# A change to a kernel

A Trainium2 kernel in Tile. Each change is traced through the code before it is run; then its result is given, and at the end why.

## The inputs

From the reference program:

~~~python
D_MODEL = 1024
BATCH = 1
SEQ = 1024
DEPTH = 1
D_MIX = D_MODEL
N_MIXERS = 4
GROUP_W = D_MIX // N_MIXERS
HEAD_DIM = 64
N_HEADS_GROUP = GROUP_W // HEAD_DIM
QK_SCALE = HEAD_DIM ** -0.5
POOL_WINDOWS = (2, 4, 8, 16)
POOL_CH = GROUP_W // len(POOL_WINDOWS)
MAX_WINDOW = 16
RWKV_DECAY_LORA = 64
RWKV_A_LORA = 64
RWKV_GATE_LORA = 128
RWKV_COLS = 3 * GROUP_W + RWKV_DECAY_LORA + RWKV_A_LORA + RWKV_GATE_LORA
RWKV_GN_EPS = 64e-5
GLA_GATE_LORA = 16
GLA_GATE_TAU = 16.0
GLA_COLS = 4 * GROUP_W + GLA_GATE_LORA
CHUNK = 64
D_IN = GROUP_W + 4 * GROUP_W + RWKV_COLS + GLA_COLS
D_FF = 2816
NORM_EPS = 1e-6
GATE_FLOOR = 1e-30
kernel_name = 'hymba_style_pool_hgrn2_rwkv7_gla_macaron'
_drawn_inputs = setup_inputs
def setup_inputs(seed: int = 0) -> dict:
    key = jax.random.key(seed)
    ks = jax.random.split(key, 32)
    f32 = jnp.float32
    L, D, G = DEPTH, D_MODEL, GROUP_W
    def dense(k, shape, fan_in):
        return jax.random.normal(k, shape, f32) * fan_in ** -0.5
    def gain(k, shape):
        return 1.0 + 0.1 * jax.random.normal(k, shape, f32)
    def small(k, shape, s):
        return s * jax.random.normal(k, shape, f32)
    return {
        'x': jax.random.normal(ks[0], (BATCH, SEQ, D), f32),
        'norm_ffn1': gain(ks[1], (L, D)),
        'ffn1_w_in': dense(ks[2], (L, D, 2 * D_FF), D),
        'ffn1_w_out': dense(ks[3], (L, D_FF, D), D_FF),
        'norm_mix': gain(ks[4], (L, D)),
        'w_in': dense(ks[5], (L, D, D_IN), D),
        'w_out': dense(ks[6], (L, D_MIX, D), D_MIX),
        'pool_w': dense(ks[7], (L, len(POOL_WINDOWS), POOL_CH, POOL_CH), POOL_CH),
        'pool_b': small(ks[8], (L, G), 0.01),
        'pool_scale': gain(ks[9], (L, G)),
        'hgrn_lb_logits': small(ks[10], (L, G), 0.5),
        'hgrn_norm': gain(ks[11], (L, G)),
        'rwkv_mu': jax.random.uniform(ks[12], (L, RWKV_COLS), f32),
        'rwkv_w0': jax.random.uniform(ks[13], (L, G), f32, -4.0, 0.0),
        'rwkv_w2': dense(ks[14], (L, RWKV_DECAY_LORA, G), RWKV_DECAY_LORA),
        'rwkv_a0': small(ks[15], (L, G), 0.5),
        'rwkv_a2': dense(ks[16], (L, RWKV_A_LORA, G), RWKV_A_LORA),
        'rwkv_g2': dense(ks[17], (L, RWKV_GATE_LORA, G), RWKV_GATE_LORA),
        'rwkv_k_k': 0.85 + small(ks[18], (L, G), 0.1),
        'rwkv_k_a': gain(ks[19], (L, G)),
        'rwkv_r_k': small(ks[20], (L, G), 0.1),
        'rwkv_ln_w': gain(ks[21], (L, G)),
        'rwkv_ln_b': small(ks[22], (L, G), 0.01),
        'gla_w2': dense(ks[23], (L, GLA_GATE_LORA, G), GLA_GATE_LORA),
        'gla_b': small(ks[24], (L, G), 0.5),
        'gla_norm': gain(ks[25], (L, G)),
        'norm_ffn2': gain(ks[26], (L, D)),
        'ffn2_w_in': dense(ks[27], (L, D, 2 * D_FF), D),
        'ffn2_w_out': dense(ks[28], (L, D_FF, D), D_FF),
        'norm_final': gain(ks[29], (D,)),
    }
def setup_inputs(seed=0):
    import zlib
    import numpy as np
    out = dict(_drawn_inputs(seed))
    spreads = {}
    factors = {'pool_b': 8.0, 'rwkv_w2': 2.848, 'rwkv_k_k': 29.744, 'rwkv_ln_b': 26.139}
    for name, (base, spread) in spreads.items():
        noise = np.random.default_rng([zlib.crc32(name.encode()), seed]).standard_normal(out[name].shape)
        drawn = base * np.exp(spread * noise) if base else spread * noise
        out[name] = __import__('jax').numpy.asarray(drawn.astype(out[name].dtype))
    for name, factor in factors.items():
        out[name] = (out[name] * factor).astype(out[name].dtype)
    return out
~~~

## The kernel

This version passes the check below. Parts that the changes do not touch are left out, as marked.

~~~python
import numpy as np
import concourse.bass as bass
import concourse.tile as tile
from concourse import mybir
from concourse.masks import make_identity
F32 = mybir.dt.float32
F32R = mybir.dt.float32r
U32 = mybir.dt.uint32
AF = mybir.ActivationFunctionType
ALU = mybir.AluOpType
AX = mybir.AxisListType
PSUM = bass.MemoryType.PSUM
DRAM = bass.MemoryType.DRAM
P = 128
D = 1024
T = 1024
H = 512
KT = D // P
# ... lines 19 to 23 left out
LAT = dict(vt=2.0, prep=12.0, score=1.0, inv=24.0, ga=0.6, m0=1.0, m1=1.0, m2=1.0, m3=1.0, m4=1.0, m5=1.0,
           ch1=0.6, ch2=0.6, ch3=0.6, gn=9.0, gn2=0.5, z=1.2, lv=0.9, kt=0.8, gs=2.5, go=6.0, pool=6.0)
RC = float(np.exp(-0.5))
C_HQ, C_HF, C_HI, C_HG = 256, 512, 768, 1024
C_RR, C_RK, C_RV, C_XW, C_XG = 1280, 1536, 1792, 2048, 2176
C_GQ, C_GK, C_GV, C_GG, C_GA = 2304, 2560, 2816, 3072, 3328
# ... lines 30 to 46 left out
    for tl in range(2):
# ... lines 48 to 54 left out
        self.tc, self.nc, self.on, self.last, self.clk = tc, tc.nc, False, None, 0.0
# ... lines 56 to 64 left out
    def matmul(self, out, lhsT, rhs, **kw):
        n = 1
        for d in out.shape[1:]:
            n *= d
        return self._add(self.nc.tensor.matmul(out, lhsT=lhsT, rhs=rhs, **kw),
                         n * 0.42e-3 if rhs.dtype == F32R else max(n * 1.68e-3, 0.04))
# ... lines 71 to 75 left out
class Thread:
    def __init__(self, gen, ready=0.0):
        self.gen, self.ready, self.need = gen, ready, ()
class Trunk:
    def __init__(self, tc, ctx, A, out):
        self.tc, self.nc, self.A, self.out = tc, tc.nc, A, out
        self.ctx = ctx
        nc = self.nc
        self.te = PE(tc)
        self.cp = ctx.enter_context(tc.tile_pool(name="const", bufs=1))
        self.wp = ctx.enter_context(tc.tile_pool(name="weights", bufs=2))
        self.xp = ctx.enter_context(tc.tile_pool(name="acts", bufs=16))
        self.mm = self.pg = self.px = ctx.enter_context(tc.tile_pool(name="ps", bufs=2, space=PSUM))
        self.flip = 0
        self.dp = ctx.enter_context(tc.tile_pool(name="dram", bufs=1, space=DRAM))
# ... lines 91 to 104 left out
    def wload(self, src, nk, c, splits=2):
        nc = self.nc
        raw = self.wp.tile([P, 1088], F32, name="wraw")
        rv = raw[:, :nk * c].rearrange("p (k c) -> p k c", c=c)
        for ap, off, n in src:
            nc.sync.dma_start(rv[:, :, off:off + (n or c)], ap)
        step = nk // splits
        res = []
        for s in range(splits):
            hi = self.wp.tile([P, 544], F32R, name="whi", bufs=4)
            lo = self.wp.tile([P, 544], F32R, name="wlo", bufs=4)
            sl = slice(s * step * c, (s + 1) * step * c)
            n = step * c
            nc.scalar.copy(hi[:, :n], raw[:, sl])
            nc.vector.tensor_tensor(lo[:, :n], raw[:, sl], hi[:, :n].bitcast(F32), op=ALU.subtract)
            for j in range(step):
                res.append((hi[:, j * c:(j + 1) * c], lo[:, j * c:(j + 1) * c]))
        return res
    def bank(self):
        self.flip ^= 1
        return self.mm.tile([P, H], F32, name="mm" if self.flip else "pg")
    def acc3(self, out, pairs):
        for _ in self.steps3(out, pairs):
            pass
    def steps3(self, out, pairs):
        te = self.te
        n = len(pairs)
        for i, ((ah, al), (bh, bl)) in enumerate(pairs):
            te.matmul(out, lhsT=ah, rhs=bh, start=i == 0, stop=False)
            te.matmul(out, lhsT=ah, rhs=bl, start=False, stop=False)
            te.matmul(out, lhsT=al, rhs=bh, start=False, stop=i == n - 1)
# ... lines 136 to 143 stand in the diff
        else:
            nc.scalar.activation(hi, src, AF.Identity, scale=scale)
            nc.vector.scalar_tensor_tensor(lo, src, scale, hi.bitcast(F32), op0=ALU.mult, op1=ALU.subtract)
# ... lines 147 to 152 stand in the diff
        tr = self
        class Pairs(dict):
            def __missing__(d, key):
                k, h = key
                t = tr.rtile() if len(d) < 21 else tr.gtile()
                d[k & ~1, h] = t[:, 0:H]
                d[k | 1, h] = t[:, H:2 * H]
                d["t", k // 2, h] = t
                return d[key]
        return Pairs()
    def sumsq_add(self, wk, h, x):
        nc = self.nc
        if self.sq[h] is None:
            self.sq[h] = wk.tile([P, H], F32, name="sqacc", bufs=2)
            nc.scalar.activation(self.sq[h], x, AF.Square)
# ... lines 168 to 171 left out
    def rstd(self, h):
        nc = self.nc
        ps = self.px.tile([P, H], F32, name="px")
# ... lines 175 to 177 left out
        tok = self.cp.tile([P, 4], F32, name="rstok", bufs=2)
# ... lines 179 to 186 left out
        self.sq[h] = None
# ... lines 188 to 192 left out
        self.sq = [None, None]
# ... lines 194 to 205 left out
    def prep(self, wk, g, h):
# ... lines 207 to 209 left out
        self.xs = [[None, None] for _ in range(KT)]
        self.rs, self.rt = [None, None], [None, None]
# ... lines 212 to 216 left out
    def ffn_in(self, wk, w_in, f):
        nc = self.nc
        wv = w_in.rearrange("(k p) f -> p k f", p=P)
# ... lines 220 to 229 left out
        for h in range(2):
# ... lines 231 to 236 left out
            hi = wk.tile([P, H], F32R, name="hh", bufs=self.hb)
            lo = wk.tile([P, H], F32R, name="hl", bufs=self.hb)
# ... lines 239 to 243 left out
    def ffn1(self, wk, w_in, w_out):
        nc = self.nc
        wo = w_out.rearrange("(f p) d -> p f d", p=P)
        for b0, nb in self.BLOCKS:
# ... lines 248 to 262 left out
            else:
                ws = [self.wload([(wo[:, b0:b0 + nb, n * P:(n + 4) * P], 0, None)], nb, 512) for n in (0, 4)]
# ... lines 265 to 321 left out
    def run(self, mix=True):
        A, tc, nc = self.A, self.tc, self.nc
        with tc.tile_pool(name="ld", bufs=2) as wk:
            self.load_x(wk)
        with tc.tile_pool(name="f1", bufs=2) as wk:
# ... lines 327 to 333 left out
        with tc.tile_pool(name="f2", bufs=2) as wk:
            self.gf = wk.tile([P, D], F32, name="gf", bufs=1)
            nc.scalar.dma_start(self.gf, A["norm_final"].broadcast_to([P, D]))
            self.hb = 8
            self.norm(wk, "g2")
            self.ffn2(wk, A["ffn2_w_in"][0], A["ffn2_w_out"][0])
    def mixers(self):
        tc = self.tc
        with tc.tile_pool(name="mc", bufs=1) as mc, tc.tile_pool(name="mx", bufs=2) as mx, \
                tc.tile_pool(name="po", bufs=1, space=PSUM) as po, \
                tc.tile_pool(name="py", bufs=1, space=PSUM) as py:
# ... lines 345 to 367 stand in the diff
        r = next(t.gen, self)
        if r is self:
            self.threads.remove(t)
        elif isinstance(r, list):
            t.need, t.ready = r, te.clk
        else:
            t.need, t.ready = (), te.clk + r
    def spawn(self, gen, us):
        self.threads.append(Thread(gen, self.te.clk + us))
    def dense_stream(self):
        jobs = self.jobs
        w = jobs[0][0]()
        for i, (_, body) in enumerate(jobs):
            nw = jobs[i + 1][0]() if i + 1 < len(jobs) else None
            yield from body(w)
            w = nw
    def plan(self):
        nc, v, mx = self.nc, self.v, self.mx
        on = {}
# ... lines 387 to 390 left out
                s = mx.tile([P, 528], F32, name="raw", bufs=2)[:, :H]
# ... lines 392 to 395 left out
            s = mx.tile([P, 528], F32, name="raw", bufs=2)[:, :H]
# ... lines 397 to 407 left out
        def tok(key, c0, ga=None, hs=(0, 1)):
            return [(lambda: self.wtok(c0, ga), lambda w: self.dense_tok(w, key, ga, hs))]
        def wa(hs):
            return mixed(("wa",), C_XW, 6, act(AF.Tanh, slice(0, 64)), hs)
        def xg(hs):
            return mixed(("xg",), C_XG, 7, act(AF.Sigmoid), hs)
        def rkv(pr, hs):
            return (mixed(("k", pr), C_RK + pr * P, 2 + pr, None, hs) + mixed(("r", pr), C_RR + pr * P, pr, None, hs)
                    + mixed(("v", pr), C_RV + pr * P, 4 + pr, None, hs))
        def gqk(pr, hs):
            return plain(("gq", pr), C_GQ + pr * P, None, hs) + plain(("gk", pr), C_GK + pr * P, None, hs)
        def gg(pr, hs):
            return plain(("gg", pr), C_GG + pr * P, gla_gate(pr), hs)
        def hgrn(pr, hs):
            return (plain(("hf", pr), C_HF + pr * P, act(AF.Sigmoid), hs)
# ... lines 423 to 434 stand in the diff
        self.rmask = mc.tile([P, P + 33], F32, name="rmask")
        nc.gpsimd.dma_start(self.rmask[:, 0:P], A["cst"][:, 0:P])
        nc.gpsimd.dma_start(self.rmask[:, P:P + 33], A["cst"][:, P + ng:P + ng + 33])
        self.invc = self.rmask[:, P:P + 32]
        self.odd16 = self.rmask[:, P + 32:P + 33]
# ... lines 440 to 445 stand in the diff
        nc.gpsimd.memset(self.Sb, 0.0)
        self.sel = mc.tile([P, 2], F32, name="sel")
# ... lines 448 to 454 stand in the diff
        nc.gpsimd.dma_start(self.w2a2[0:64], A["rwkv_w2"][0])
        nc.gpsimd.dma_start(self.w2a2[64:128], A["rwkv_a2"][0])
        self.g2 = mc.tile([P, 256], F32, name="g2")
        nc.gpsimd.dma_start(self.g2, A["rwkv_g2"][0])
        self.glaw = mc.tile([16, 256], F32, name="glaw")
        nc.gpsimd.dma_start(self.glaw, A["gla_w2"][0])
        self.lnw = mc.tile([P, 256], F32, name="lnw")
        nc.gpsimd.dma_start(self.lnw, A["rwkv_ln_w"].broadcast_to([P, 256]))
        self.pw = mc.tile([P, 2, P], F32, name="pw")
        nc.gpsimd.memset(self.pw, 0.0)
        for g in range(4):
            q = g % 2
            nc.gpsimd.dma_start(self.pw[q * 64:q * 64 + 64, g // 2, q * 64:q * 64 + 64], A["pool_w"][0, g])
        self.omu = mc.tile([P, 8], F32, name="omu")
        nc.vector.tensor_scalar(self.omu, self.v["mu"], -1.0, 1.0, op0=ALU.mult, op1=ALU.add)
        self.oka = mc.tile([P, 2], F32, name="oka")
        nc.vector.tensor_scalar(self.oka, self.v["k_a"], -1.0, 1.0, op0=ALU.mult, op1=ALU.add)
# ... lines 472 to 490 left out
        self.xd = {}
# ... lines 492 to 496 left out
    def stile(self):
        return self.mx.tile([P, H], F32, name="st", bufs=3)
    def ttile(self):
        return self.mx.tile([P, 528], F32, name="t", bufs=6)
# ... lines 501 to 503 left out
        self.pd[key] = d
        self.stored[key] = self.te.clk
    def fetch(self, tag, *key, bufs=4):
        t = self.mx.tile([P, H], F32, name=tag, bufs=bufs)
        self.nc.sync.dma_start(t, self.pd[key])
        return t
    def landed(self, *keys):
        return max(max(self.stored[k] for k in keys) + 8.0 - self.te.clk, 4.0)
    def wcols(self, c0):
        wv = self.A["w_in"][0].rearrange("(k p) f -> p k f", p=P)
        return self.wload([(wv[:, :, c0:c0 + P], 0, P)], KT, P)
    def wtok(self, c0, ga):
        wv = self.A["w_in"][0].rearrange("(k p) f -> p k f", p=P)
        n = 256 + (16 if ga is not None else 0)
        w = []
        for kh in range(2):
            ks = slice(kh * 4, kh * 4 + 4)
            src = [(wv[:, ks, c0:c0 + 256], 0, 256)]
# ... lines 522 to 525 left out
    def dense(self, w, h):
        ps = self.mm.tile([P, H], F32, name="mm")
        yield from self.steps3(ps, [(w[k], self.xs[k][h]) for k in range(KT)])
        return ps
    def dense_p(self, w, key, hs, post=None):
# ... lines 531 to 537 left out
    def dense_mixed(self, w, j, key, hs, post=None):
        nc = self.nc
        for h in hs:
            ps = yield from self.dense(w, h)
            raw = self.mx.tile([P, 528], F32, name="raw", bufs=2)
# ... lines 543 to 554 left out
    def dense_tok(self, w, key, ga, hs):
        nc, te = self.nc, self.te
        n = 256 + (16 if ga is not None else 0)
        for h in hs:
            v = [self.stile().rearrange("p (j c) -> p j c", j=4) for _ in range(2)]
            gt = self.mx.tile([P, 4, 16], F32, name="gat", bufs=2) if ga is not None else None
            for j in range(4):
                ps = self.mm.tile([P, H], F32, name="mm")
                yield from self.steps3(ps[:, :n], [((self.xs[k][h][0][:, j * P:(j + 1) * P],
                                                     self.xs[k][h][1][:, j * P:(j + 1) * P]), w[k]) for k in range(KT)])
                for pr in range(2):
                    nc.scalar.activation(v[pr][:, j], ps[:, pr * P:(pr + 1) * P], AF.Identity,
                                         scale=self.rt[h][:, j:j + 1])
# ... lines 568 to 573 left out
    def gla_decay(self, gt, h):
        nc, te = self.nc, self.te
        ps = self.px.tile([P, H], F32, name="px")
        for j in range(4):
            te.transpose(ps[0:16, j * P:(j + 1) * P], gt[:, j], self.ident)
        g = self.mx.tile([P, 528], F32, name="raw", bufs=2)
        nc.scalar.copy(g[0:16, :H], ps[0:16])
        yield LAT["ga"]
        for pr in range(2):
# ... lines 583 to 585 left out
            l = self.mx.tile([P, 528], F32, name="raw", bufs=2)[:, :H]
            a = self.stile()
            nc.scalar.activation(l, ps, AF.Abs, bias=bias)
            nc.vector.tensor_scalar(a, ps, bias, 0.0, op0=ALU.add, op1=ALU.min)
            nc.scalar.activation(l, l, AF.Exp, scale=-1.0)
            nc.scalar.activation(l, l, AF.Ln, bias=self.ones[:, 0:1])
            nc.vector.tensor_tensor(a, a, l, op=ALU.subtract)
            nc.scalar.activation(a, a, AF.Exp, scale=1.0 / 16)
# ... lines 594 to 606 stand in the diff
        yield keys
        wa, k, r, v = [self.fetch("rin", *key) for key in keys]
# ... lines 609 to 629 stand in the diff
        yield LAT["vt"]
# ... lines 631 to 665 stand in the diff
            hd = c2 // 2
            hs = slice(hd * 64, hd * 64 + 64)
            for i in range(4):
                c = 4 * (c2 % 2) + i
                te.matmul(ps[:, i], lhsT=bk[hs, c].rearrange("p x t -> p (x t)"), rhs=rK[hs, c].rearrange("p x t -> p (x t)"), start=True, stop=True)
            ss = slice(4 * c2, 4 * c2 + 4)
            nc.vector.tensor_tensor(Ak[:, ss], ps[:, :, 64:128], mask(64), op=ALU.mult)
            nc.vector.tensor_tensor(Ar[:, ss], ps[:, :, 0:64], mask(0), op=ALU.mult)
            if c2 in (1, 2):
                yield LAT["score"]
# ... lines 676 to 685 stand in the diff
                te.transpose(ps[:, i], bk[:, c4 * 4 + i].rearrange("p x t -> p (x t)"), self.ident)
            nc.scalar.copy(BT[:, c4 * 4:c4 * 4 + 4], ps)
        yield LAT["score"]
        ps = self.px.tile([P, H], F32, name="px")
        for j in range(4):
            te.matmul(ps[:, 2 * j:2 * j + 2], lhsT=sq[:, j * P:(j + 1) * P], rhs=self.sel, start=True, stop=True)
        d2 = mx.tile([P, 8], F32, name="d2", bufs=2)
# ... lines 693 to 698 stand in the diff
            for hd in range(2):
                hs = slice(hd * 64, hd * 64 + 64)
                te.matmul(ps[0:64, hs], lhsT=Ak[64:128, 8 * hd + c], rhs=UV[64:128, c // 2, c % 2, hs],
                          start=S is None, stop=True, skip_group_check=True)
        for c in range(8):
            j, par = c // 2, c % 2
            ts = slice(par * 64, par * 64 + 64)
            uv = UV[:, j, par]
            if S is not None:
                te.matmul(ps[0:64, 0:P], lhsT=rK[:, c, 1], rhs=S, start=True, stop=True)
            values(c)
            if S is not None:
                te.matmul(O[ts, j], lhsT=rK[:, c, 0], rhs=S, start=True, stop=True)
            rhs = mx.tile([64, P], F32, name="rhs", bufs=2)
# ... lines 713 to 727 left out
            for hd in range(2):
                hs = slice(hd * 64, hd * 64 + 64)
                te.matmul(ps[hs, 2 * P:2 * P + 64], lhsT=BT[:, c, hs], rhs=uv[:, hs], start=True, stop=True)
            Sn = self.sbd[2 * pr + c % 2]
            for hd in range(2):
                hs = slice(hd * 64, hd * 64 + 64)
                if S is None:
                    nc.vector.tensor_scalar(Sn[hs, hs], ps[hs, 2 * P:2 * P + 64], wc[hs, c:c + 1], None, op0=ALU.mult)
                else:
                    nc.vector.scalar_tensor_tensor(Sn[hs, hs], ps[hs, 2 * P:2 * P + 64], wc[hs, c:c + 1], Sw[hs],
                                                   op0=ALU.mult, op1=ALU.add)
            for hd in range(2):
                hs = slice(hd * 64, hd * 64 + 64)
                te.matmul(O[ts, j, hs], lhsT=Ar[:, 8 * hd + c], rhs=uv[:, hs], start=S is None, stop=True,
                          skip_group_check=True)
            S = Sn
# ... lines 744 to 749 stand in the diff
        cs = slice(pr * P, (pr + 1) * P)
        col = lambda n: self.v[n][:, pr:pr + 1]
        o, t = [mx.tile([P, H], F32, name="go", bufs=3) for _ in range(2)]
        o8 = o[:, :H].rearrange("p (g v) -> p g v", v=64)
        t8 = t[:, :H].rearrange("p (g v) -> p g v", v=64)
        bc = lambda s: s.unsqueeze(2).broadcast_to([P, 8, 64])
        nc.scalar.copy(o[:, :H], O.rearrange("p j c -> p (j c)"))
        mu = mx.tile([P, 8], F32, name="gmu", bufs=2)
        nc.vector.tensor_reduce(mu, o8, axis=AX.X, op=ALU.add)
        nc.vector.tensor_scalar(mu, mu, 1.0 / 64, None, op0=ALU.mult)
        nc.vector.tensor_tensor(o8, o8, bc(mu), op=ALU.subtract)
        nc.scalar.activation(t[:, :H], o[:, :H], AF.Square)
        va = mx.tile([P, 8], F32, name="gva", bufs=2)
        nc.vector.tensor_reduce(va, t8, axis=AX.X, op=ALU.add)
        nc.vector.tensor_scalar(va, va, 1.0 / 64, GN_EPS, op0=ALU.mult, op1=ALU.add)
# ... lines 765 to 767 left out
        nc.vector.tensor_tensor(o4, o4, self.lnw[:, cs].unsqueeze(1).broadcast_to([P, 4, P]), op=ALU.mult)
        nc.vector.tensor_tensor(t8, vt.rearrange("p j (x v) -> p (j x) v", v=64), bc(d2), op=ALU.mult)
        nc.vector.tensor_tensor(o[:, :H], o[:, :H], t[:, :H], op=ALU.add)
        yield [("xg", h)]
        xg = self.fetch("go", "xg", h, bufs=3)
        yield max(self.landed(("xg", h)), LAT["gn"])
        ps = self.px.tile([P, H], F32, name="px")
        te.matmul(ps, lhsT=self.g2[:, cs], rhs=xg, start=True, stop=True)
        nc.scalar.copy(t[:, :H], ps)
        yield LAT["gn2"]
        ps = self.px.tile([P, H], F32, name="px")
        for j in range(4):
# ... lines 780 to 792 stand in the diff
                              ld[u * 16:u * 16 + 16, :, u * 16:u * 16 + 16].rearrange("c q i -> q c i"))
        for j in range(1, 15):
            n = 15 - j
            tv = t2[0:64, 0:j * n].rearrange("p (c i) -> p c i", i=n)
            nc.gpsimd.tensor_tensor(tv, M[:, j:j + 1, j + 1:16].broadcast_to([64, j, n]),
                                    M[:, 0:j, j:j + 1].broadcast_to([64, j, n]), op=ALU.mult)
            nc.gpsimd.tensor_tensor(M[:, 0:j, j + 1:16], M[:, 0:j, j + 1:16], tv, op=ALU.add)
        nc.gpsimd.memset(t1[0:64, 0:256:17], 1.0)
        xd = self.dp.tile([64, 16, 16], F32, name="xd", bufs=2)
        nc.sync.dma_start(xd, M)
        for b in range(2):
            for u in range(2):
                q = b * 32 + u * 16
                nc.sync.dma_start(XT[q:q + 16, :, q:q + 16],
                                  xd[u * 32 + b * 16:u * 32 + b * 16 + 16].rearrange("y c i -> c y i"))
        yield LAT["m1"]
        Xn = t2[0:64, 0:256].rearrange("p (y c) -> p y c", c=16)
        Y = t1[0:64, 256:512].rearrange("p (y c) -> p y c", c=16)
# ... lines 811 to 818 left out
        ps = self.px.tile([P, H], F32, name="px")
        pv = ps[:, 0:256].rearrange("p (y c) -> p y c", c=16)
        for b in range(2):
            bs, b2 = slice(b * 32, b * 32 + 16), slice(b * 32, b * 32 + 32)
            for s in range(16):
                te.matmul(pv[b2, s], lhsT=XT[bs, s, b2], rhs=Xn[bs, s], start=True, stop=True)
        nc.scalar.activation(Y, pv[0:64], AF.Identity, scale=self.odd16[0:64])
        yield LAT["m2"]
        ps = self.px.tile([P, H], F32, name="px")
        pv = ps[:, 0:256].rearrange("p (y c) -> p y c", c=16)
        for b in range(2):
            bs, b2 = slice(b * 32, b * 32 + 16), slice(b * 32, b * 32 + 32)
            for s in range(16):
                te.matmul(pv[bs, s], lhsT=Y[b2, s], rhs=XT[b2, s, b * 32 + 16:b * 32 + 32],
                                 start=True, stop=True)
        for b in range(2):
            bs = slice(b * 32, b * 32 + 16)
# ... lines 836 to 842 stand in the diff
        nc.scalar.copy(Xn, ps[0:32])
        yield LAT["m5"]
        ps = self.px.tile([P, 16, 32], F32, name="px")
        for s in range(16):
            te.matmul(ps[32:64, s], lhsT=XT[0:32, s, 32:64], rhs=Xn[:, s], start=True, stop=True)
        nc.scalar.copy(Y[32:64], ps[32:64])
        yield LAT["m4"]
        ps = self.px.tile([P, 16, 32], F32, name="px")
        for s in range(16):
            te.matmul(ps[0:32, s], lhsT=Y[32:64, s], rhs=XT[32:64, s, 32:64], start=True, stop=True)
        nc.scalar.copy(XT[0:32, :, 32:64], ps[0:32])
        return XT
    def gates(self):
        self.units = []
        S = {n: [None, None] for n in ("gla", "hgrn")}
        for h in range(2):
            yield from self.gla(h, S["gla"])
            yield from self.hgrn(h, S["hgrn"])
    def attend(self, pr, h, q, k, la, V, S):
        nc, mx, te = self.nc, self.mx, self.te
# ... lines 863 to 865 left out
        PT = self.PT
# ... lines 867 to 885 left out
        ps = self.px.tile([P, H], F32, name="px")
# ... lines 887 to 892 left out
        for i, m in enumerate(levels):
# ... lines 894 to 899 left out
            if m < 64:
                queries(i + 1)
                dst = PT.rearrange("p j x (n y m) -> p (j x) n y m", y=2, m=m)[:, :, :, 1]
# ... lines 903 to 909 left out
        ps = self.pg.tile([P, 4, P], F32, name="pg")
# ... lines 911 to 915 left out
        ps = self.pg.tile([P, H], F32, name="pg")
# ... lines 917 to 931 left out
        S = mx.tile([P, 64], F32, name="Sg", bufs=5)
# ... lines 933 to 951 left out
        nc, te = self.nc, self.te
# ... lines 953 to 955 left out
        ps = self.pg.tile([P, H], F32, name="pg")
        for j in range(4):
            te.transpose(ps[:, j * P:(j + 1) * P], o[:, j * P:(j + 1) * P], self.ident)
        nc.vector.tensor_tensor(gate, ps, gate, op=ALU.mult)
        self.store(gate, "y", yi, h)
    def gla(self, h, S):
        nc, mx = self.nc, self.mx
        for pr in range(2):
# ... lines 964 to 976 left out
            s = mx.tile([P, 8], F32, name="gs", bufs=2)
# ... lines 978 to 983 left out
    def hgrn(self, h, S):
        nc, mx = self.nc, self.mx
        ss = mx.tile([P, 2, 4], F32, name="hss", bufs=2)
        os = []
        for pr in range(2):
            keys = [("hq", pr, h), ("hf", pr, h), ("hi", pr, h)]
            yield keys
            self.units.append(("y", 2 + pr, h))
            q, f, V = [self.fetch("gin", *key) for key in keys]
            la = self.gtile()
            l, a = la[:, 0:H], la[:, H:2 * H]
            nc.vector.tensor_scalar(f, f, self.olb[:, pr:pr + 1], self.lbv[:, pr:pr + 1], op0=ALU.mult, op1=ALU.add)
            nc.vector.tensor_scalar(a, f, GATE_FLOOR, None, op0=ALU.max)
            nc.vector.tensor_scalar(f, f, -1.0, 1.0, op0=ALU.mult, op1=ALU.add)
            nc.vector.tensor_tensor(l, q, f, op=ALU.mult)
            nc.vector.tensor_tensor(q, q, a, op=ALU.mult)
            self.late = self.landed(*keys) + 1.4
            o, S[pr] = yield from self.attend(pr, h, q, f, la, V, S[pr])
            t = self.stile()
            nc.scalar.activation(t, o, AF.Square)
            nc.vector.tensor_reduce(ss[:, pr], t.rearrange("p (j c) -> p j c", c=P), axis=AX.X, op=ALU.add)
            os.append(o)
        s = mx.tile([P, 8], F32, name="gs", bufs=2)
        nc.vector.tensor_tensor(s[:, 0:4], ss[:, 0], ss[:, 1], op=ALU.add)
        nc.vector.tensor_scalar(s[:, 0:4], s[:, 0:4], 1.0 / 256, NORM_EPS, op0=ALU.mult, op1=ALU.add)
        nc.gpsimd.tensor_tensor(s[:, 0:4], s[:, 0:4], self.mhalf[:, 0:4], op=ALU.pow)
        for pr in range(2):
# ... lines 1011 to 1055 stand in the diff
        te.matmul(ps, lhsT=self.pw[:, tl], rhs=w, start=True, stop=True)
        nc.vector.tensor_scalar(w, ps, self.v["pool_b"][:, tl:tl + 1], self.v["pool_scale"][:, tl:tl + 1],
                                op0=ALU.add, op1=ALU.mult)
# ... lines 1059 to 1095 stand in the diff
    src = {"g1": "norm_ffn1", "gm": "norm_mix", "g2": "norm_ffn2", "mu": "rwkv_mu", "pool_b": "pool_b",
           "pool_scale": "pool_scale", "lb": "hgrn_lb_logits", "hgrn_norm": "hgrn_norm", "w0": "rwkv_w0",
           "a0": "rwkv_a0", "k_k": "rwkv_k_k", "k_a": "rwkv_k_a", "r_k": "rwkv_r_k", "ln_b": "rwkv_ln_b",
           "gla_b": "gla_b", "gla_norm": "gla_norm"}
    arr = {"vec": np.concatenate([col(inp[src[n]]) for n, _ in VEC], axis=1)}
# ... lines 1101 to 1103 left out
    for n in ("x", "ffn1_w_in", "ffn1_w_out", "w_in", "w_out", "pool_w", "rwkv_w2", "rwkv_a2", "rwkv_g2",
# ... lines 1105 to 1107 left out
def kernel(**inputs):
    from contextlib import ExitStack
# ... lines 1110 to 1113 left out
    A, arrays = {}, {}
    for n, a in arr.items():
        A[n] = nc.dram_tensor(f"in_{n}", a.shape, mybir.dt.from_np(a.dtype), kind="ExternalInput").ap()
# ... lines 1117 to 1122 left out
~~~

## The check

Each version is built for the chip and then run in the instruction-level simulator with its race detector on. The run must end, and the outputs must be finite and agree with the reference within bounds. A version can fail by a data race, a semaphore race, a deadlock, NaN or inf, wrong values, a read of memory that it has not written, or a refusal by the build. The simulator fills memory that was never written with NaN and refuses most reads of bytes that still belong to an earlier tile. Tile gives a tile its slot at its first write; tiles of one tag take their slots in the order in which the code first writes them, while other ready work may be reordered; a deadlock over slots is found when the kernel is built.

## Change 1, to the kernel above

~~~diff
--- before.py
+++ after.py
@@ -136,8 +136,8 @@
             yield
     def split(self, src, scale=None):
         nc = self.nc
-        hi = self.xp.tile([P, H], F32R, name="xs", bufs=32)
-        lo = self.xp.tile([P, H], F32R, name="xs", bufs=32)
+        t = self.xp.tile([P, 2 * H], F32R, name="xs", bufs=16)
+        hi, lo = t[:, 0:H], t[:, H:2 * H]
         if scale is None:
             nc.scalar.copy(hi, src)
             nc.vector.tensor_tensor(lo, src, hi.bitcast(F32), op=ALU.subtract)
@@ -147,6 +147,8 @@
         return hi, lo
     def rtile(self):
         return self.xp.tile([P, 1024], F32, name="gr", bufs=7)
+    def xtile(self):
+        return self.xp.tile([P, 2 * H], F32, name="xs", bufs=16)
     def gtile(self):
         return self.xp.tile([P, 1024], F32, name="gg", bufs=1)
     def pairs(self):
@@ -345,23 +347,25 @@
             self.mc, self.mx, self.po, self.py = mc, mx, po, py
             self.mix_consts()
             self.spill()
-            self.pd, self.stored = {}, {}
+            self.pd, self.stored, self.xe = {}, {}, {}
             self.plan()
             self.weave()
             self.w_out()
     def weave(self):
         te = self.te
         te.on, te.last, te.clk = True, None, 0.0
-        self.threads = [Thread(self.rwkv()), Thread(self.gates())]
+        self.threads = [Thread(self.rwkv()), Thread(self.rwkv_aside()), Thread(self.gates())]
         dense = self.dense_stream()
         while True:
             now = [t for t in self.threads if t.ready <= te.clk and all(k in self.stored for k in t.need)]
             if now:
                 self.step(min(now, key=lambda t: t.ready))
-            elif next(dense, self) is self:
-                if not self.threads:
-                    break
-                te.clk = max(te.clk, min(t.ready for t in self.threads))
+            else:
+                r = next(dense, self)
+                if r is not None:
+                    if not self.threads:
+                        break
+                    te.clk = max(te.clk, min(t.ready for t in self.threads if all(k in self.stored for k in t.need)))
         te.on = False
     def step(self, t):
         te = self.te
@@ -423,12 +427,22 @@
                     + plain(("hq", pr), C_HQ + pr * P, silu, hs))
         def hg(pr, hs):
             return plain(("hg", pr), C_HG + pr * P, hgrn_gate(pr), hs)
-        def half(a):
-            return (wa(a) + rkv(0, a) + tok("gv", C_GV, C_GA, a) + gqk(0, a) + gqk(1, a) + tok("hi", C_HI, None, a)
-                    + hgrn(0, a) + rkv(1, a) + gg(0, a) + hgrn(1, a) + gg(1, a) + xg(a) + hg(0, a) + hg(1, a))
-        self.jobs = half((0,)) + half((1,))
-        for tl in range(2):
-            self.jobs += [(lambda tl=tl: self.wcols(tl * P), lambda w, tl=tl: self.dense_pool(w, tl))]
+        def pool(hs):
+            return [(lambda tl=tl: self.wcols(tl * P), lambda w, tl=tl: self.dense_pool(w, tl, hs)) for tl in range(2)]
+        def done():
+            self.stored["half",] = self.te.clk
+            return
+            yield
+        def wout(n):
+            return [(lambda: self.wout_cols(n), lambda w: self.wout_early(w, n))]
+        a, b = (0,), (1,)
+        self.jobs = wa(a) + rkv(0, a) + tok("gv", C_GV, C_GA, a) + gqk(0, a) + gqk(1, a) + rkv(1, a)
+        self.jobs += tok("hi", C_HI, None, a) + hgrn(0, a) + gg(0, a) + hgrn(1, a) + gg(1, a) + xg(a) + pool(a)
+        self.jobs += hg(0, a) + hg(1, a) + [(lambda: None, lambda w: done())]
+        self.jobs += wa(b) + rkv(0, b) + rkv(1, b) + tok("gv", C_GV, C_GA, b) + gqk(0, b) + gqk(1, b) + gg(0, b)
+        self.jobs += tok("hi", C_HI, None, b) + hgrn(0, b) + gg(1, b) + hgrn(1, b) + xg(b) + hg(0, b) + hg(1, b) + pool(b)
+        for n in range(KT):
+            self.jobs += wout(n)
     def mix_consts(self):
         nc, A, mc = self.nc, self.A, self.mc
         ng = 64 * len(GLA_LEVELS)
@@ -440,6 +454,7 @@
         self.gmask = mc.tile([P, ng], U32, name="gmask")
         nc.gpsimd.dma_start(self.gmask, A["msk"])
         self.carry = mc.tile([P, 8], F32, name="carry")
+        self.pcarry = mc.tile([P, 2, 16], F32, name="pcarry")
         self.PT = mc.tile([P, 4, 2, P], F32, name="PT")
         nc.gpsimd.memset(self.PT, 0.0)
         self.Sb = mc.tile([P, 4, P], F32, name="Sb")
@@ -448,7 +463,7 @@
         nc.vector.memset(self.sel, 0.0)
         nc.vector.memset(self.sel[0:64, 0:1], 1.0)
         nc.vector.memset(self.sel[64:128, 1:2], 1.0)
-        self.smask = mc.tile([P, H], F32, name="smask")
+        self.smask = mc.tile([P, H], mybir.dt.bfloat16, name="smask")
         nc.vector.memset(self.smask, 1.0)
         nc.vector.memset(self.smask[:, 0:H:64], 0.0)
         self.w2a2 = mc.tile([P, 256], F32, name="w2a2")
@@ -594,13 +609,21 @@
             self.store(a, "la", pr, h)
     def rwkv(self):
         self.rS = [None, None]
-        for h in range(2):
-            for pr in range(2):
-                yield from self.rwkv_unit(pr, h)
-    def rwkv_unit(self, pr, h):
+        yield from self.rwkv_unit(0, 0, self.rtile, self.ttile)
+        yield from self.rwkv_unit(1, 0, self.rtile, self.ttile)
+        yield from self.rwkv_unit(1, 1, self.rtile, self.ttile)
+    def rwkv_aside(self):
+        spare = []
+        def small():
+            if not spare:
+                t = self.xtile()
+                spare.extend([t[:, 0:H], t[:, H:2 * H]])
+            return spare.pop(0)
+        yield [("half",)]
+        yield from self.rwkv_unit(0, 1, self.xtile, small)
+    def rwkv_unit(self, pr, h, rtile, ttile):
         nc, mx, te = self.nc, self.mx, self.te
         cs = slice(pr * P, (pr + 1) * P)
-        S = self.rS[pr]
         col = lambda n: self.v[n][:, pr:pr + 1]
         c8 = lambda t: t[:, :H].rearrange("p (c t) -> p c t", t=64)
         keys = [("wa", h), ("k", pr, h), ("r", pr, h), ("v", pr, h)]
@@ -609,21 +632,20 @@
         yield self.landed(*keys)
         ps = self.px.tile([P, H], F32, name="px")
         te.matmul(ps, lhsT=self.w2a2[0:64, cs], rhs=wa[0:64], start=True, stop=True)
-        sg = self.ttile()
+        sg = ttile()
         nc.scalar.activation(sg[:, :H], ps, AF.Sigmoid, bias=col("w0"))
         ps = self.px.tile([P, H], F32, name="px")
         te.matmul(ps, lhsT=self.w2a2[64:128, cs], rhs=wa[64:128], start=True, stop=True)
-        a = self.ttile()
+        a = ttile()
         nc.scalar.activation(a[:, :H], ps, AF.Sigmoid, bias=col("a0"))
-        kk, sq = self.ttile(), self.ttile()
-        nc.scalar.activation(sq[:, :H], k, AF.Square, scale=col("k_k"))
+        kk = ttile()
         nc.scalar.activation(kk[:, :H], k, AF.Identity, scale=col("k_k"))
-        cum = self.ttile()
+        cum = ttile()
         nc.vector.tensor_tensor_scan(cum[:, :H], self.smask, sg[:, :H], 0.0,
                                      op0=ALU.mult, op1=ALU.add)
         nc.vector.tensor_tensor(sg[:, :H], cum[:, :H], sg[:, :H], op=ALU.subtract)
-        rK = self.rtile().rearrange("p (c x t) -> p c x t", x=2, t=64)
-        em = self.ttile()
+        rK = rtile().rearrange("p (c x t) -> p c x t", x=2, t=64)
+        em = ttile()
         nc.scalar.activation(em[:, :H], cum[:, :H], AF.Exp, scale=-RC)
         nc.scalar.activation(sg[:, :H], sg[:, :H], AF.Exp, scale=-RC)
         nc.scalar.activation(cum[:, :H], cum[:, :H], AF.Exp, scale=RC)
@@ -631,35 +653,39 @@
         ps = self.px.tile([P, H], F32, name="px")
         for j in range(4):
             te.transpose(ps[:, j * P:(j + 1) * P], v[:, j * P:(j + 1) * P], self.ident)
-        vt = mx.tile([P, 4, P], F32, name="vt", bufs=1)
+        vt = mx.tile([P, 4, P], F32, name="vt", bufs=2)
         nc.scalar.copy(vt, ps.rearrange("p (j c) -> p j c", c=P))
-        UV = self.rtile().rearrange("p (j x c) -> p j x c", x=2, c=P)
+        UV = rtile().rearrange("p (j x c) -> p j x c", x=2, c=P)
         nc.vector.tensor_copy(UV[64:128, :, 0], vt[0:64])
         nc.vector.tensor_copy(UV[64:128, :, 1], vt[64:128])
+        wc = mx.tile([P, 8], F32, name="wc", bufs=2)
+        nc.vector.tensor_copy(wc, c8(em)[:, :, 63])
+        nc.vector.tensor_tensor(rK[:, :, 0], r.rearrange("p (c t) -> p c t", t=64), c8(em), op=ALU.mult)
+        nc.vector.tensor_tensor(rK[:, :, 1], c8(kk), c8(sg), op=ALU.mult)
+        km = ttile()
+        nc.vector.tensor_scalar(km[:, :H], a[:, :H], col("k_a"), self.oka[:, pr:pr + 1], op0=ALU.mult, op1=ALU.add)
+        nc.vector.tensor_tensor(km[:, :H], km[:, :H], k, op=ALU.mult)
+        nc.vector.tensor_tensor(a[:, :H], kk[:, :H], a[:, :H], op=ALU.mult)
+        bk = rtile().rearrange("p (c x t) -> p c x t", x=2, t=64)
+        nc.vector.tensor_tensor(bk[:, :, 0], c8(a), c8(cum), op=ALU.mult)
+        nc.vector.tensor_tensor(bk[:, :, 1], c8(km), c8(cum), op=ALU.mult)
+        sq = ttile()
+        nc.scalar.activation(sq[:, :H], k, AF.Square, scale=col("k_k"))
+        ks = sq
+        sq = ttile()
+        nc.vector.scalar_tensor_tensor(sq[:, :H], r, col("r_k"), km[:, :H], op0=ALU.mult, op1=ALU.mult)
+        yield LAT["prep"]
         ps = self.px.tile([P, H], F32, name="px")
         for c in range(8):
-            te.matmul(ps[0:64, 2 * c:2 * c + 2], lhsT=sq[:, c * 64:(c + 1) * 64], rhs=self.sel,
+            te.matmul(ps[0:64, 2 * c:2 * c + 2], lhsT=ks[:, c * 64:(c + 1) * 64], rhs=self.sel,
                       start=True, stop=True)
         n2 = mx.tile([64, 16], F32, name="n2", bufs=2)
         nn2 = mx.tile([64, 16], F32, name="nn2", bufs=2)
         nc.vector.tensor_scalar(n2, ps[0:64, 0:16], 1e-24, None, op0=ALU.max)
         nc.vector.reciprocal(n2, n2)
         nc.vector.tensor_scalar(nn2, n2, -1.0, None, op0=ALU.mult)
-        wc = mx.tile([P, 8], F32, name="wc", bufs=2)
-        nc.vector.tensor_copy(wc, c8(em)[:, :, 63])
-        nc.vector.tensor_tensor(rK[:, :, 0], r.rearrange("p (c t) -> p c t", t=64), c8(em), op=ALU.mult)
-        nc.vector.tensor_tensor(rK[:, :, 1], c8(kk), c8(sg), op=ALU.mult)
-        km = self.ttile()
-        nc.vector.tensor_scalar(km[:, :H], a[:, :H], col("k_a"), self.oka[:, pr:pr + 1], op0=ALU.mult, op1=ALU.add)
-        nc.vector.tensor_tensor(km[:, :H], km[:, :H], k, op=ALU.mult)
-        nc.vector.tensor_tensor(a[:, :H], kk[:, :H], a[:, :H], op=ALU.mult)
-        bk = self.rtile().rearrange("p (c x t) -> p c x t", x=2, t=64)
-        nc.vector.tensor_tensor(bk[:, :, 0], c8(a), c8(cum), op=ALU.mult)
-        nc.vector.tensor_tensor(bk[:, :, 1], c8(km), c8(cum), op=ALU.mult)
-        nc.vector.scalar_tensor_tensor(sq[:, :H], r, col("r_k"), km[:, :H], op0=ALU.mult, op1=ALU.mult)
-        yield LAT["prep"]
-        Ar = self.rtile().rearrange("p (s t) -> p s t", t=64)
-        Ak = self.rtile().rearrange("p (s t) -> p s t", t=64)
+        Ar = rtile().rearrange("p (s t) -> p s t", t=64)
+        Ak = rtile().rearrange("p (s t) -> p s t", t=64)
         mask = lambda o: self.rmask[:, o:o + 64].unsqueeze(1).broadcast_to([P, 4, 64])
         for c2 in range(4):
             ps = self.px.tile([P, 4, P], F32, name="px")
@@ -676,10 +702,10 @@
         AkL = Ak[0:64].rearrange("p (x c) t -> p x c t", x=2)
         nc.vector.tensor_tensor(AkL, AkL, nn2.rearrange("p (c x) -> p x c", x=2).unsqueeze(3)
                                 .broadcast_to([64, 2, 8, 64]), op=ALU.mult)
-        inv = self.inverse(Ak)
+        inv = self.inverse(Ak, ttile)
         next(inv)
         yield LAT["score"]
-        BT = self.rtile().rearrange("p (c k) -> p c k", k=P)
+        BT = rtile().rearrange("p (c k) -> p c k", k=P)
         for c4 in range(2):
             ps = self.px.tile([P, 4, P], F32, name="px")
             for i in range(4):
@@ -693,6 +719,10 @@
         nc.scalar.copy(d2, ps[:, 0:8])
         yield LAT["inv"]
         XT = yield from inv
+        n = 2 * h + pr
+        if n > 0:
+            yield [("chain", n - 1)]
+        S = self.rS[pr]
         O = self.po.tile([P, 4, P], F32, name="po")
         ps = self.py.tile([P, H], F32, name="py")
         def values(c):
@@ -744,6 +774,7 @@
             if c < 7:
                 yield LAT["ch3"]
         self.rS[pr] = S
+        self.stored["chain", n] = te.clk
         self.spawn(self.group_norm(pr, h, O, vt, d2), 0.0)
     def group_norm(self, pr, h, O, vt, d2):
         nc, mx, te = self.nc, self.mx, self.te
@@ -780,13 +811,13 @@
             te.transpose(ps[:, j * P:(j + 1) * P], o[:, j * P:(j + 1) * P], self.ident)
         nc.vector.scalar_tensor_tensor(t, ps, col("ln_b"), t, op0=ALU.add, op1=ALU.mult)
         self.store(t, "y", 4 + pr, h)
-    def inverse(self, Ak):
+    def inverse(self, Ak, ttile):
         nc, te = self.nc, self.te
         XT = Ak[0:64]
         ld = self.dp.tile([32, 32, 32], F32, name="ld", bufs=2)
         for b in range(2):
             nc.sync.dma_start(ld[:, b * 16:b * 16 + 16], XT[b * 32:b * 32 + 32, :, b * 32:b * 32 + 32])
-        t1, t2, t3 = [self.ttile() for _ in range(3)]
+        t1, t2 = [ttile() for _ in range(2)]
         M = t1[0:64, 0:256].rearrange("p (c i) -> p c i", i=16)
         for u in range(2):
             nc.sync.dma_start(M[u * 32:u * 32 + 32],
@@ -836,7 +867,7 @@
             (nc.scalar.copy if b else nc.vector.tensor_copy)(XT[bs, :, b * 32 + 16:b * 32 + 32], pv[bs])
         yield LAT["m3"]
         Xn = t2[0:32, :H].rearrange("p (y c) -> p y c", c=32)
-        Y = t3[0:64, :H].rearrange("p (y c) -> p y c", c=32)
+        Y = t1[0:64, :H].rearrange("p (y c) -> p y c", c=32)
         ps = self.px.tile([P, 16, 32], F32, name="px")
         for s in range(16):
             te.transpose(ps[0:32, s], XT[0:32, s, 0:32], self.ident[0:32, 0:32])
@@ -1011,45 +1042,41 @@
             o4 = os[pr].rearrange("p (j c) -> p j c", c=P)
             nc.vector.tensor_tensor(o4, o4, s[:, 0:4].unsqueeze(2).broadcast_to([P, 4, P]), op=ALU.mult)
             self.spawn(self.gated_out(os[pr], 2 + pr, h, "hg", pr, h), 0.0)
-    def dense_pool(self, wt, tl):
+    def dense_pool(self, wt, tl, hs):
         nc, mx = self.nc, self.mx
-        raws = []
-        if True:
-            for h in range(2):
-                ps = yield from self.dense(wt, h)
-                raw = mx.tile([P, 528], F32, name="raw", bufs=2)
-                nc.vector.tensor_tensor(raw[:, 16:528], ps, self.rs[h], op=ALU.mult)
+        for h in hs:
+            ps = yield from self.dense(wt, h)
+            raw = mx.tile([P, 528], F32, name="raw", bufs=2)
+            nc.vector.tensor_tensor(raw[:, 16:528], ps, self.rs[h], op=ALU.mult)
+            if h == 0:
+                nc.gpsimd.memset(raw[:, 0:16], 0.0)
+                nc.gpsimd.tensor_copy(self.pcarry[:, tl], raw[:, 512:528])
+            else:
+                nc.gpsimd.tensor_copy(raw[:, 0:16], self.pcarry[:, tl])
+            s, t = self.ttile(), self.ttile()
+            seq = [(slice(0, P), 1)]
+            seq += [(slice(64, P), 2)] if tl == 0 else [(slice(0, P), 2), (slice(0, P), 4), (slice(64, P), 8)]
+            src, lo = raw, 0
+            done = {}
+            for ps_, sh in seq:
+                dst = s if src is not s else t
+                lo += sh
+                nc.vector.tensor_tensor(dst[ps_, lo:528], src[ps_, lo:528], src[ps_, lo - sh:528 - sh], op=ALU.add)
+                for g in range(2):
+                    if ps_.start <= g * 64:
+                        done[g] = dst
+                src = dst
+            w = self.stile()
+            for g in range(2):
+                gs = slice(g * 64, g * 64 + 64)
+                win = (2, 4, 8, 16)[tl * 2 + g]
+                nc.vector.scalar_tensor_tensor(w[gs], done[g][gs, 16:528], 1.0 / win, raw[gs, 16:528],
+                                               op0=ALU.mult, op1=ALU.subtract)
                 if h == 0:
-                    nc.gpsimd.memset(raw[:, 0:16], 0.0)
-                else:
-                    nc.gpsimd.tensor_copy(raw[:, 0:16], raws[0][:, 512:528])
-                raws.append(raw)
-            for h in range(2):
-                raw = raws[h]
-                s, t = self.ttile(), self.ttile()
-                seq = [(slice(0, P), 1)]
-                seq += [(slice(64, P), 2)] if tl == 0 else [(slice(0, P), 2), (slice(0, P), 4), (slice(64, P), 8)]
-                src, lo = raw, 0
-                done = {}
-                for ps_, sh in seq:
-                    dst = s if src is not s else t
-                    lo += sh
-                    nc.vector.tensor_tensor(dst[ps_, lo:528], src[ps_, lo:528], src[ps_, lo - sh:528 - sh], op=ALU.add)
-                    for g in range(2):
-                        if ps_.start <= g * 64:
-                            done[g] = dst
-                    src = dst
-                w = mx.tile([P, H], F32, name="gin", bufs=4)
-                for g in range(2):
-                    gs = slice(g * 64, g * 64 + 64)
-                    win = (2, 4, 8, 16)[tl * 2 + g]
-                    nc.vector.scalar_tensor_tensor(w[gs], done[g][gs, 16:528], 1.0 / win, raw[gs, 16:528],
-                                                   op0=ALU.mult, op1=ALU.subtract)
-                    if h == 0:
-                        e = mx.tile([P, 16], F32, name="pe", bufs=2)
-                        nc.vector.tensor_tensor(e[gs], done[g][gs, 16:32], self.invc[gs, 16 * tl:16 * tl + 16], op=ALU.mult)
-                        nc.vector.tensor_tensor(w[gs, 0:16], e[gs], raw[gs, 16:32], op=ALU.subtract)
-                self.spawn(self.pool_out(w, tl, h), LAT["pool"])
+                    e = mx.tile([P, 16], F32, name="pe", bufs=2)
+                    nc.vector.tensor_tensor(e[gs], done[g][gs, 16:32], self.invc[gs, 16 * tl:16 * tl + 16], op=ALU.mult)
+                    nc.vector.tensor_tensor(w[gs, 0:16], e[gs], raw[gs, 16:32], op=ALU.subtract)
+            self.spawn(self.pool_out(w, tl, h), LAT["pool"])
     def pool_out(self, w, tl, h):
         nc, te = self.nc, self.te
         ps = self.px.tile([P, H], F32, name="px")
@@ -1059,37 +1086,43 @@
         self.store(w, "y", tl, h)
         return
         yield
+    ORDER = (4, 6, 7, 0, 1, 2, 3, 5)
+    def wout_cols(self, n):
+        wv = self.A["w_out"][0].rearrange("(k p) d -> p k d", p=P)
+        return self.wload([(wv[:, :, n * P:(n + 1) * P], 0, P)], KT, P)
+    def wout_early(self, w, n):
+        nc = self.nc
+        if n == 0:
+            while not all(("y", k, 0) in self.stored for k in range(KT)):
+                yield "idle"
+            self.ys = {}
+            for k in range(KT):
+                t = self.stile()
+                nc.sync.dma_start(t, self.pd["y", k, 0])
+                self.ys[k] = self.split(t)
+        x = self.mx.tile([P, 528], F32, name="raw", bufs=2)[:, :H]
+        nc.sync.dma_start(x, self.xd[n // 2, 0][:, n % 2 * H:(n % 2 + 1) * H])
+        ps = self.mm.tile([P, H], F32, name="mm")
+        yield from self.steps3(ps, [(w[k], self.ys[k]) for k in self.ORDER])
+        nc.vector.tensor_tensor(x, ps, x, op=ALU.add)
+        self.xe[n] = self.dp.tile([P, H], F32, name=f"xe{n}")
+        nc.sync.dma_start(self.xe[n], x)
     def w_out(self):
         nc = self.nc
-        wv = self.A["w_out"][0].rearrange("(k p) d -> p k d", p=P)
+        self.x = self.pairs()
+        for n in range(KT):
+            nc.gpsimd.dma_start(self.x[n, 0], self.xe[n])
         ys = {}
-        for k in (4, 5, 6, 7, 0, 1):
-            for h in range(2):
-                ys[k, h] = self.split(self.fetch("gin" if (k + h) % 2 else "rin", "y", k, h))
-        self.x = self.pairs()
-        for n in range(0, KT, 2):
-            for h in range(2):
-                self.x[n, h]
-                nc.gpsimd.dma_start(self.x["t", n // 2, h], self.xd[n // 2, h])
-        def add(n, h, pairs):
-            ps = self.mm.tile([P, H], F32, name="mm")
-            self.acc3(ps, pairs)
-            x = self.x[n, h]
+        for k in self.ORDER:
+            ys[k] = self.split(self.fetch("rin" if k % 2 else "gin", "y", k, 1))
+        for n in range(KT):
+            w = self.wout_cols(n)
+            x = self.x[n, 1]
+            if n % 2 == 0:
+                nc.gpsimd.dma_start(self.x["t", n // 2, 1], self.xd[n // 2, 1])
+            ps = self.bank()
+            self.acc3(ps, [(w[k], ys[k]) for k in self.ORDER])
             nc.vector.tensor_tensor(x, ps, x, op=ALU.add)
-        for n in range(KT):
-            cs = slice(n * P, (n + 1) * P)
-            w = self.wload([(wv[:, 4:8, cs], 0, P)], 4, P) + self.wload([(wv[:, 0:2, cs], 0, P)], 2, P)
-            for h in range(2):
-                add(n, h, [(w[i], ys[k, h]) for i, k in enumerate((4, 5, 6, 7, 0, 1))])
-        for h in range(2):
-            for k in (2, 3):
-                ys[k, h] = self.split(self.fetch("gin" if (k + h) % 2 else "rin", "y", k, h))
-        ws = [self.wload([(wv[:, 2:4, c * H:(c + 1) * H], 0, H)], 2, H) for c in range(2)]
-        for h in range(2):
-            for n in range(KT):
-                c = n % 4
-                add(n, h, [((hi[:, c * P:(c + 1) * P], lo[:, c * P:(c + 1) * P]), ys[2 + i, h])
-                           for i, (hi, lo) in enumerate(ws[n // 4])])
 def host_layout(inp):
     f = lambda n: np.ascontiguousarray(inp[n])
     col = lambda a: np.ascontiguousarray(np.asarray(a).reshape(-1, P).T)
~~~

### Trace

1. Inventory, in diff order.
- `split`: one [P, 2H] tile on tag `xs`, bufs 32 to 16; `xtile` shares that tag.
- `mixers`/`weave`: `self.xe`; a third thread `rwkv_aside`; a clock jump over threads whose needs are stored.
- `plan`: new job order, pool per half, a `done` job storing `("half",)`, and eight `wout` jobs.
- `mix_consts`: `pcarry` [P,2,16]; `smask` becomes bf16.
- `rwkv`: units (0,0), (1,0), (1,1) on the main thread, (0,1) aside; `ks`/`sq` split; `vt` bufs 2; `chain` keys before `O`.
- `inverse`: `t3` gone, `Y` sits in `t1`.
- `dense_pool`: per half, `w` on tag `st`. `wout_early` and `w_out` rewritten.

2. Space. `xs` was 32 x 2048 = 65536 bytes and is 16 x 4096 = 65536. `vt` adds 2048, `smask` drops 1024, `pcarry` adds 128. Growth is about 1.1 KiB. The total cannot be formed from the printed lines.

3. Do the aside tiles fit tag `xs`? Sixteen slots hold `xs[k][h]`. After `yield [("half",)]` every h=0 job has been traced, so eight slots come free. First writes in the aside: (sg,a), (kk,cum), rK, (em,km), UV, bk, (ks,sq), Ar = 8; then Ak, (t1,t2), BT. The ninth takes the slot of (sg,a), whose last readers are the `rK[:, :, 1]` and `bk[:, :, 0]` lines; the tenth that of (kk,cum), the eleventh that of (em,km). At most eight are live. `wout_early` then needs eight for `ys`, and the h=1 tiles are past their last dense job. 8 + 8 = 16 closes it.

4. sg, a, kk, cum, em, km fill six; `ks` needs a slot of theirs, and sg is last read by `rK[:, :, 1]`, which is written before `ks`. If `dense_pool` writes its `s`, `t` while five are live, `t` waits for sg or em. Their readers need neither `t` nor km, so this only delays.

5. `inverse` with two tiles. `M` is t1[0:64, 0:256], the first `Y` is t1 256:512, and the last `Y` covers t1[0:64, :H]. By the m3 line the first `Y` has been read by the m2 matmuls and `M` is done. `Xn = t2[0:32, :H]` is a different tile or, in the aside, the other half of the same `xs` tile. Lines 811 to 818 are left out. The 512-wide halves from `small` satisfy every printed `:H` index.

6. Recurrence order. n = 2h + pr: units (0,0)=0, (1,0)=1, (0,1)=2, (1,1)=3. Unit 2 waits on `("chain", 1)` and unit 3 on `("chain", 2)`. `S = self.rS[pr]` is now read after the wait, so unit 3 sees unit 1's state and unit 2 sees unit 0's. No cycle exists among the keys. The `min(...)` in `weave` always has a runnable candidate: at an idle yield, all dense keys are stored and at most one unit waits on the chain.

7. `po` has bufs 1. The aside may write its `O` in code before `group_norm` of unit 1 copies the old one. The new matmul then waits for `nc.scalar.copy(o[:, :H], O...)`, which needs only earlier matmuls and a `go` slot. This closes if `go` slots are available, so that tag is next.

8. Tag `go`, bufs 3. Each `group_norm` writes `o` and `t` in its first step (`nc.scalar.copy(o...)`, `nc.scalar.activation(t..., AF.Square)`), then does `yield [("xg", h)]`, then fetches `xg` on the same tag. Both `o` and `t` stay live past that fetch: `nc.scalar.copy(t[:, :H], ps)` and the final transposes and store come after it. Suppose two group norms run their first step before `xg` of that half is stored. The order of first writes is oA, tA, oB, tB, xgA. Slots go oA, tA, oB; tB needs oA or tA released; both need xgA; xgA stands behind tB in the tag's order. That is a cycle.

9. Can this happen for h=0? Dense work up to `xg(a)`: a 512-column job is 24 x 0.215 = 5.2 us. wa 5, rkv 15, gv 11, gqk 21, rkv 15, hi 10, hgrn, gg, hgrn, gg 31, xg 5: about 115 us, plus thread work on the tensor engine. Unit (0,0) starts near 29. Its sleeps are 2 + 12 + about 4 + 24 + about 5 + 14 = 61, and its own tensor work is about 23, with wake delays on top: about 105. Unit (1,0) then ends near 240. `xg(a)` is stored near 195. No overlap.

10. For h=1 the spacing has changed. Formerly the second h=1 unit began after the first ended, about 100 us apart. Now both are prepared side by side and only the eight-chunk chains are serial, so their group norms start about 25 to 30 us apart. From `("half",)`: the aside has its data after wa and rkv(0,b), 21 us of dense plus 8 landed; it ends near +29 + 105 = +134, and unit 3 near +160. In those 160 us the tensor engine does about 46 us for the two units, leaving about 114 for dense and gates. `xg(b)` is stored after 5 + 31 + 11 + 21 + 5 + 10 + 10 + 5 + 10 + 5, about 114 us of dense with its own 5, and the h=1 `gla` work runs before it as well. By this count `("xg", 1)` is not yet stored when `group_norm` of unit 3 does its first step, which gives exactly step 8's order. The margin depends on `attend` and on chain lines that are left out.

11. Remaining places. `dense_pool` h=1 reads `pcarry[:, tl]`, written in the h=0 job from `raw[:, 512:528]`; the tile is [P,2,16], shapes agree. `w` on tag `st` is released by `pool_out`, which needs no `st` tile. `wout_early` waits for all `("y", k, 0)`, splits eight tiles and writes `xe[n]` in DRAM, which `w_out` reads through a tracked tile. `self.x[n, 0]` takes four `gr` tiles, then h=1 takes three more and one `gg`, matching `len(d) < 21`. All eight k values stand in `ORDER`. The bf16 `smask` holds 0 and 1 exactly, and VectorE converts streams to fp32 internally.

12. Weighing. Values, states and the shared `xs` slots close. The open fault is tag `go` with three slots and two group norms of half 1 waiting on one late `xg(b)` job; the latency estimate leans towards the cycle, without certainty. If the order falls the other way, the version passes, its riskiest access being the aside's tiles on `xs`, closed by `yield [("half",)]`. Forecast: a slot deadlock found at build.

Verdict before the run: it deadlocks (chance of passing: 46 in 100).

### Result

The version deadlocked.

~~~text
DeadlockException: Deadlock detected!
Tile go_10045 (needed by I-10051, InstActivation from kernel.py::792) is waiting for a slot of tag 'go' (without tag= or offset=, a tile's tag is its name) of pool 'mx' (bufs=3); all of that tag's slots are held by go_10044, go_9712, go_9713.
Tile gg_11410 (needed by I-11411, InstDMACopy from kernel.py::1122) is waiting for a slot of tag 'gg' (without tag= or offset=, a tile's tag is its name) of pool 'acts' (bufs=1); all of that tag's slots are held by gg_10433.
Tile whi_10559 (needed by I-10561, InstTensorCopy from kernel.py::118) is waiting for a slot of tag 'whi' (without tag= or offset=, a tile's tag is its name) of pool 'weights' (bufs=4); all of that tag's slots are held by whi_10389, whi_10459, whi_10463, whi_10555.
Tile wraw_10728 (needed by I-10729, InstDMACopy from kernel.py::110) is waiting for a slot of tag 'wraw' (without tag= or offset=, a tile's tag is its name) of pool 'weights' (bufs=2); all of that tag's slots are held by wraw_10553, wraw_10642.
If the tiles on a line above must be live at the same time, raise bufs= for their tag or give some of them another tag.
  line 1152, in kernel: with tile.TileContext(nc) as tc, ExitStack() as ctx:
~~~

## Trying a fix

Steps 8 and 10 found it: go_9712 and go_9713 are oA and tA, go_10044 is oB, and go_10045 is tB, waiting at the Square activation. Both norms must see `("xg", 1)` stored sooner; moving `xg(b)` forward supplies that without extra space.

~~~diff
--- before.py
+++ after.py
@@ -440,6 +440,6 @@
         self.jobs += tok("hi", C_HI, None, a) + hgrn(0, a) + gg(0, a) + hgrn(1, a) + gg(1, a) + xg(a) + pool(a)
         self.jobs += hg(0, a) + hg(1, a) + [(lambda: None, lambda w: done())]
-        self.jobs += wa(b) + rkv(0, b) + rkv(1, b) + tok("gv", C_GV, C_GA, b) + gqk(0, b) + gqk(1, b) + gg(0, b)
-        self.jobs += tok("hi", C_HI, None, b) + hgrn(0, b) + gg(1, b) + hgrn(1, b) + xg(b) + hg(0, b) + hg(1, b) + pool(b)
+        self.jobs += wa(b) + rkv(0, b) + rkv(1, b) + xg(b) + tok("gv", C_GV, C_GA, b) + gqk(0, b) + gqk(1, b) + gg(0, b)
+        self.jobs += tok("hi", C_HI, None, b) + hgrn(0, b) + gg(1, b) + hgrn(1, b) + hg(0, b) + hg(1, b) + pool(b)
         for n in range(KT):
             self.jobs += wout(n)
~~~

Unit 3 needs `rkv(1, b)`, and only one dense job then precedes the store of `("xg", 1)`, against the unit's prep, inverse and chain. The first norm should therefore fetch `xg` before the second writes `go`. No tile is added and the h=0 jobs stay as they were. The later h=1 gate jobs shift by one, which may move another slot order or uncover wrong values behind the deadlock; a pass is likelier. Chance of passing: 76 in 100.

The patched version passed the check.

The run confirms that storing `("xg", 1)` earlier lets this build finish with right outputs; the patched version was not run on a chip. It cures the fault by job order, giving up the change's late place for `xg(b)`. "Both norms must see" is too strong: the first norm's fetch before the second's tiles suffices. Of the gate jobs, `hg(0, b)` and `hg(1, b)` do not shift. The patch adds no key: `xg(b)`, like `xg(a)`, is kept in time only by spacing, and part of that spacing lies in left-out chain lines.

## Why change 1 failed

Tiles of one tag are first written in code order, as the statement of the check says, so a generator that holds slots and later needs one more must reach that write before others that cannot finish without more slots take the rest. In the first kernel one thread ran the units one after another, and a whole preparation and inverse lay between two group norms. That spacing, no key, protected the tag; the patched version restores enough spacing by the order of jobs, again without a key.

On a chip. The build stops while the instructions are being ordered, so no program exists and nothing reaches a chip.

The trace in hindsight. The cause is the one forecast; step 8 decided it. Step 10's choice of half 1 rested on estimated latencies and on left-out `attend` and chain lines. The message confirms the slot cycle but names neither units nor times; the pass after moving only `xg(b)` supports half 1. The patched version passes with the `xs` sharing, the chain keys, the two-tile `inverse` and the `pcarry` path unchanged, which supports steps 3, 5, 6 and 11 in the simulator. Step 3 gives the order of first writes wrongly in two places: `rK` is first written after `em` and `UV`, and `Ar` after `Ak`. Its counts of tiles are not changed by that.

To carry over. When a change lets two generators run side by side, count, for each tag, the tiles a generator still holds across a `yield` and then needs one more of, and check that what two of them suspended there hold, plus the one tile more, fits in `bufs`. Here two tiles each plus a later fetch on three slots deadlock unless a key, the order of the jobs or mere spacing keeps the holders apart; a key does so whatever the latencies, mere spacing does not.
